# A change to a kernel

A Trainium2 kernel in raw Bass. Each change is traced through the code before it is run; then its result is given, and at the end why.

## The inputs

From the reference program:

~~~python
D_MODEL = 1024
BATCH = 1
SEQ = 1024
DEPTH = 2
N_MIXERS = 3
EPS = 1e-6
D_FF = 4 * D_MODEL
MLSTM_HEADS = 4
MLSTM_DV = D_MODEL // MLSTM_HEADS
MLSTM_DQK = MLSTM_DV // 2
MLSTM_CHUNK = 128
GATE_SOFTCAP = 15.0
MLSTM_QK = MLSTM_HEADS * MLSTM_DQK
MLSTM_IN = 2 * MLSTM_QK + 2 * D_MODEL + 2 * MLSTM_HEADS
DIFF_HEADS = 8
DIFF_DH = D_MODEL // (2 * DIFF_HEADS)
DIFF_DV = 2 * DIFF_DH
Q_BLOCK = 128
ROPE_THETA = 10000.0
SSD_INNER = 2 * D_MODEL
SSD_HEADDIM = 64
SSD_HEADS = SSD_INNER // SSD_HEADDIM
SSD_GROUPS = 8
SSD_STATE = 128
SSD_CONV = 4
SSD_CHUNK = 128
SSD_BC = SSD_GROUPS * SSD_STATE
SSD_CONV_DIM = SSD_INNER + 2 * SSD_BC
SSD_IN = SSD_INNER + SSD_CONV_DIM + SSD_HEADS
kernel_name = 'hybrid_mlstm_diffattn_ssd_trunk'
~~~

The reference program's inputs, by name, type and shape:

~~~text
x: float32 [1, 1024, 1024]
ln_mix: float32 [2, 1024]
ln_mlp: float32 [2, 1024]
w_up: float32 [2, 1024, 4096]
w_down: float32 [2, 4096, 1024]
ln_f: float32 [1024]
mlstm_w_in: float32 [1, 1024, 3080]
mlstm_b_gate: float32 [1, 8]
mlstm_norm: float32 [1, 1024]
mlstm_w_out: float32 [1, 1024, 1024]
diff_w_in: float32 [1, 1024, 3072]
diff_lam: float32 [1, 4, 64]
diff_norm: float32 [1, 128]
diff_w_out: float32 [1, 1024, 1024]
ssd_w_in: float32 [0, 1024, 6176]
ssd_conv_w: float32 [0, 4, 4096]
ssd_conv_b: float32 [0, 4096]
ssd_dt_bias: float32 [0, 32]
ssd_A_log: float32 [0, 32]
ssd_D: float32 [0, 32]
ssd_norm: float32 [0, 2048]
ssd_w_out: float32 [0, 2048, 1024]
~~~

## The kernel

This version passes the check below. Parts that the changes do not touch are left out, as marked.

~~~python
import math
import concourse.bass as bass
from concourse import mybir
from contextlib import ExitStack
import numpy as np
D = 1024
S = 1024
P = 128
NT = D // P
HALF = S // 2
NB = S // P
DFF = 4 * D
MH = 4
# ... lines 14 to 16 left out
EPS = 1e-6
# ... lines 18 to 40 left out
class Chain:
    def __init__(self, engine, sem):
        self.engine, self.sem, self.base, self.n = engine, sem, 0, 0
    def link(self, ins):
        ins.then_inc(self.sem, 1)
        self.n += 1
        self.engine.wait_ge(self.sem, self.base + self.n)
# ... lines 48 to 51 left out
class Feed:
    def __init__(self, do, total):
        self.do, self.total, self.at = do, total, 0
    def __call__(self, n):
        end = min(self.at + n, self.total)
        self.do(self.at, end)
        self.at = end
def trunk(nc, x, ln_mix, ln_mlp, w_up, w_down, ln_f, m_w_in, m_b, m_norm, m_w_out,
# ... lines 60 to 64 left out
    G_MIX = [1, 1 + 24 + 8]
# ... lines 66 to 70 left out
    def tokens(role):
        return 2 - role
# ... lines 73 to 101 left out
    def t_at(layer, unit, t, q):
        return T_LAYER * layer + 8 * ((unit + 1) // 2) + 2 * t + q + 1
    def h_at(layer, c, block, q):
        return 8 * (4 * layer + c) + 2 * block + q + 1
# ... lines 106 to 111 stand in the diff
    for slot in range(3):
        seq = [(layer, c, s_) for layer in range(2) for c in range(1, 4) for s_ in range(STAGES)
               if stage_of(2 * c, s_) % 3 == slot]
        B_LOADS.update({key: 16 * (i + 1) for i, key in enumerate(seq)})
# ... lines 116 to 120 left out
    xs = nc.dram_tensor("xs", [STAGES, P, 2, 4, HALF], f32, kind="Internal").ap()
    with ExitStack() as ctx:
        def sem(name):
            return ctx.enter_context(nc.semaphore(name))
        def sb(name, shape, dt=f32, stack=ctx):
            return stack.enter_context(nc.sbuf_tensor(name, shape, dt))
        h = sb("h", [P, NT, S])
        rstd_bc = sb("rstd_bc", [P, 2, HALF])
        acc = sb("acc", [P, 2, HALF])
        with ExitStack() as s:
            a12d = sb("a12d", [P, 4, HALF], stack=s)
        relu = sb("relu", [P, 2, HALF])
        sq = sb("sq", [P, 2, HALF])
        ident = sb("ident", [P, P])
# ... lines 135 to 137 left out
        gains = sb("gains", [P, 6 * NT + 1])
        again = sb("again", [P, 1])
        gbias = sb("gbias", [36, 2])
        small = sb("small", [P, 12, NB])
# ... lines 142 to 149 left out
        w_hi = sb("w_hi", [P, 2, NT, P], f32r)
        w_lo = sb("w_lo", [P, 2, NT, P], f32r)
# ... lines 152 to 162 left out
        one = ((hi_low, hi_high), (lo_low, lo_high))
        def piece(t, d, half):
            return t[d // 4][:, half, d % 4]
        with ExitStack() as s:
            x_tok = sb("x_tok", [P, NB, D], stack=s)
        with ExitStack() as s:
            m_next = sb("m_next", [P, 4, S], stack=s)
            m_cur = sb("m_cur", [P, 4, S], stack=s)
            mo = sb("mo", [P, 2, S], stack=s)
# ... lines 172 to 200 left out
        def h_block(i, role, q):
            half = tokens(role)
            t = 4 * (i - 1) + 2 * q
            return h[:, t:t + 2, half * HALF:(half + 1) * HALF]
        def flat(t):
            return t.rearrange("p a b -> p (a b)")
        sc, rowsel, rows = sq, relu, flat(acc[:, :, :])
        mv_cur, mk_cur, mq_cur = m_cur[:, 0:2], m_cur[:, 2], m_cur[:, 3]
        kw, em, pm, qs = (cb[:, 2 * j:2 * j + 2] for j in range(4))
        selrow = flat(cb[:, :, :])
        hnf = flat(hn[:, :, :])
        g_z = flat(rowsel[:, :, :])
        g_ti, g_tf, g_ex = (flat(sc[q:q + MH]) for q in (0, 32, 64))
        g_nlf, g_afloor, g_akey, g_astate = (flat(nm[q:q + MH]) for q in (0, 32, 64, 96))
        g_li, g_nb = hnf[0:MH, 0:S], hnf[0:MH, S:2 * S]
        g_m = m_cur[0:MH, 0]
        g_out = m_cur[:, 1]
        gain = gains[:, 0:5 * NT].rearrange("p (e t) -> p e t", t=NT)
        ROW = [0, 2, 1, 3, 4]
        mgain = gains[:, 5 * NT:6 * NT]
        gain_rows = relu[0:6 * NT + 1, 1, 0:P]
        vtok = relu[:, :, :].rearrange("p a b -> p (a b)").rearrange("p (n d) -> p n d", d=P)
        o8 = sq[:, :, :].rearrange("p a b -> p (a b)").rearrange("p (n d) -> p n d", d=P)
# ... lines 224 to 229 stand in the diff
            return (dps if q == 0 else mps)[:, 0:2]
        def out_bank(n, j):
            return [aps[:, j], aps[:, 2 + j], dps[:, j]][n % 3]
        gain_ld, const_ld, cs_ld = sem("gain_ld"), sem("const_ld"), sem("cs_ld")
        gain_done, gain_ready = sem("gain_done"), sem("gain_ready")
        gate_split, z_ready = sem("gate_split"), sem("z_ready")
        gate_ld = sem("gate_ld")
        x_ld = [sem(f"x_ld{d}") for d in range(NT)]
# ... lines 238 to 240 left out
        half_done = sem("half_done")
        evac = sem("evac")
        act_ready = sem("act_ready")
        emit_hi = sem("emit_hi")
# ... lines 245 to 251 left out
        hs_done = sem("hs_done")
        p1_read, p2_read, p5_read, u2_read = sem("p1_read"), sem("p2_read"), sem("p5_read"), sem("u2_read")
        u3_read, p3_read, p4_read = sem("u3_read"), sem("p3_read"), sem("p4_read")
        relu_ready, h_ready = sem("relu_ready"), sem("h_ready")
# ... lines 256 to 262 stand in the diff
        reloaded = [sem("early_reloaded"), sem("late_reloaded")]
        dve_chain, act_chain, pool_chain = sem("dve_chain"), sem("act_chain"), sem("pool_chain")
        lam_sums, lam_exp = sem("lam_sums"), sem("lam_exp")
        gate_act, gate_dve = sem("gate_act"), sem("gate_dve")
# ... lines 267 to 286 left out
        def _(sp):
            def load_panel(g, slot, src):
                if g is not None:
                    sp.wait_ge(w_split, g - 2)
                sp.dma_start(w_raw[:, slot], src).then_inc(w_ld[slot], 16)
            def tiles(w, col):
# ... lines 293 to 301 stand in the diff
                    "e (t p) -> (e t) p", p=P)
                sp.dma_start(gain_rows[row:row + src.shape[0]], src).then_inc(gain_ld, 16)
            gcol0 = 2 * MH * MQ + 2 * D
            sp.wait_ge(const_ok, 1)
            for j in range(2):
# ... lines 307 to 313 stand in the diff
                    g = G_MIX[layer] + 6 * i
                    for p in range(6):
                        if layer == 0:
# ... lines 317 to 322 left out
                        else:
                            w = a_w
                            col = (p % 3) * D + (2 * i + p // 3) * P
# ... lines 326 to 338 stand in the diff
                    six(i)
                w = (m_w_out if layer == 0 else a_w_out)[0]
                for p in range(2):
# ... lines 342 to 353 left out
            def up_block(layer, c, i, j):
                return w_up[layer][512 * (j - 1):512 * j, c * D + 512 * (i - 1):c * D + 512 * i].rearrange(
                    "(t p) n -> p t n", p=P)
            def down_block(layer, c, i, j):
                return w_down[layer][c * D + 512 * (j - 1):c * D + 512 * j, 512 * (i - 1):512 * i].rearrange(
                    "(t p) n -> p t n", p=P)
            def load_a(name, src):
                sp.dma_start(RAW[name][:, :, :], src).then_inc(raw_ld[name], 16)
# ... lines 362 to 373 left out
            def mlp_loads(layer):
                if layer == 0:
                    sp.wait_ge(y_out, 4 * MH)
# ... lines 377 to 382 left out
                sp.wait_ge(half_done, 2 * (G_OUT[layer] + 8))
# ... lines 384 to 387 left out
                sp.wait_ge(act_ready, 16 * (2 * layer + 2))
# ... lines 389 to 439 left out
        def _(pool):
            nc.gpsimd.memset(w_raw[:, 0], 0.0).then_inc(const_ok, 1)
            nc.gpsimd.memset(ident[:, :], 0.0).then_inc(pool_chain, 1)
# ... lines 443 to 446 left out
            nc.gpsimd.affine_select(out=ident[:, :], in_=ident[:, :], compare_op=ALU.not_equal,
# ... lines 448 to 452 left out
            nc.gpsimd.affine_select(out=mask_qk[:, :], in_=mask_qk[:, :], compare_op=ALU.is_ge,
                                    fill=NEG, base=0, pattern=[[-1, P]],
                                    channel_multiplier=1).then_inc(const_ok, 1)
# ... lines 456 to 462 stand in the diff
                                        ones[:, :].unsqueeze(1).broadcast_to([P, NT, P]),
                                        ALU.mult).then_inc(pool_chain, 1)
                pool.wait_ge(pool_chain, 4 + g)
# ... lines 466 to 476 stand in the diff
                    split(start + 2 * i, 1, i + (start + 1) // 2)
                    split(start + 1 + 2 * i, 0, i + (start + 1) // 2)
            def split_early(layer):
                hi, lo = one
                pool.wait_ge(half_done, 2 * G_OUT[layer])
                for t in range(EARLY[layer]):
# ... lines 483 to 489 left out
                    nc.gpsimd.tensor_tensor(rows_[0], rows_[1],
                                            ones[:, :].unsqueeze(1).unsqueeze(1).broadcast_to([P, 2, 4, P]),
                                            ALU.mult).then_inc(y_early_hi, 1)
                    pool.wait_ge(y_early_hi, EARLY[0] * layer + t + 1)
                    nc.gpsimd.tensor_tensor(rows_[2], rows_[1], rows_[0].bitcast(f32),
                                            ALU.subtract).then_inc(y_early, 1)
            def rotate(hd, j):
# ... lines 497 to 501 left out
                nc.gpsimd.tensor_tensor(x, x, partner, ALU.add).then_inc(rot_ready, 1)
# ... lines 503 to 509 left out
            def a_sums(layer, unit):
# ... lines 511 to 519 left out
                for q in range(2):
                    if unit > 0:
                        pool.wait_ge(a_ready, half_stage(layer, unit - 1, 4 if up else 5, q))
                    nc.gpsimd.tensor_tensor(half_of(s_blk, q), half_of(a21, q), half_of(RAW[a22], q),
                                            ALU.add).then_inc(a_added, 1)
                pool.wait_ge(raw_ld["a11"], loaded_at(layer, unit))
                for q in range(2):
                    nc.gpsimd.tensor_tensor(half_of(a21, q), half_of(a11, q), half_of(a21, q),
                                            ALU.subtract).then_inc(a_added, 1)
                for q in range(2):
                    pool.wait_ge(a_ready, half_stage(layer, unit, s1_at, q))
                    nc.gpsimd.tensor_tensor(half_of(s_blk, q), half_of(s_blk, q), half_of(a11, q),
                                            ALU.subtract).then_inc(a_added, 1)
                pool.wait_ge(raw_ld[a12], loaded_at_own(layer, unit // 2))
                for q in range(2):
                    pool.wait_ge(a_ready, half_stage(layer, unit, s2_at, q))
                    nc.gpsimd.tensor_tensor(half_of(s_blk, q), half_of(RAW[a12], q), half_of(s_blk, q),
                                            ALU.subtract).then_inc(a_added, 1)
# ... lines 538 to 559 left out
        def _(pe):
            def half_panel(g, slot, half, hi, lo, ready=None, base=0, hook=None):
                if half == 0:
                    pe.wait_ge(w_split, g)
                pe.wait_ge(evac, 2 * g + half - 1)
                for k in range(NT):
                    if ready is not None:
                        pe.wait_ge(ready, base + emitted(k, half) + 1)
                    rh, rl = piece(hi, k, half), piece(lo, k, half)
                    nc.tensor.matmul(dps[:, half], w_hi[:, slot, k], rh, start=(k == 0), stop=False)
                    nc.tensor.matmul(dps[:, half], w_lo[:, slot, k], rh, start=False, stop=False)
                    last = nc.tensor.matmul(dps[:, half], w_hi[:, slot, k], rl, start=False,
                                            stop=(k == NT - 1))
                    if hook and k == 3:
                        hook()
                last.then_inc(half_done, 1)
            def dense(x_in, g0, slot0, start, end):
                for u in range(start, end):
                    p, half, k = u // 16, (u // 8) % 2, u % 8
                    g, slot = g0 + p, (slot0 + p) % 2
                    if k == 0:
                        if half == 0:
                            pe.wait_ge(w_split, g)
                        pe.wait_ge(evac, 2 * g + half - 1)
                    rh, rl = (piece(t, k, half) for t in x_in)
                    nc.tensor.matmul(dps[:, half], w_hi[:, slot, k], rh, start=(k == 0), stop=False)
                    nc.tensor.matmul(dps[:, half], w_lo[:, slot, k], rh, start=False, stop=False)
                    last = nc.tensor.matmul(dps[:, half], w_hi[:, slot, k], rl, start=False, stop=(k == NT - 1))
                    if k == NT - 1:
                        last.then_inc(half_done, 1)
            def sum_half(half, to=mps):
                for j in range(4 * half, 4 * half + 4):
                    last = nc.tensor.matmul(to[:, 0, j:j + 1], acc[:, half, (j % 4) * P:(j % 4 + 1) * P],
                                            ones[:, 0:1], start=True, stop=True)
# ... lines 594 to 601 stand in the diff
                pe.wait_ge(rstd_ready, e + 1)
                for j in range(NB):
                    last = nc.tensor.matmul(to[:, j // 4, (j % 4) * P:(j % 4 + 1) * P],
                                            rstd[:, j:j + 1].broadcast_to([P, P]), ident[:, :],
                                            start=True, stop=True)
                last.then_inc(bc_done, 1)
            def first_panel(g, e):
                half_panel(g, g % 2, 0, *one, act_ready, 16 * e)
                sum_squares(e)
                half_panel(g, g % 2, 1, *one, act_ready, 16 * e,
                           hook=lambda: broadcast_rstd(e))
            def panels(g, slot0, n, hi, lo, ready=None, base=0, skip=0):
                for p in range(skip, n):
                    for half in range(2):
                        half_panel(g + p, (slot0 + p) % 2, half, hi, lo,
# ... lines 617 to 692 left out
            def out_tile(layer, half, k):
                g, slot, (hi, lo) = G_OUT[layer], G_OUT[layer] % 2, one
                rh, rl = piece(hi, k, half), piece(lo, k, half)
                nc.tensor.matmul(dps[:, half], w_hi[:, slot, k], rh, start=(k == 0), stop=False)
                nc.tensor.matmul(dps[:, half], w_lo[:, slot, k], rh, start=False, stop=False)
                return nc.tensor.matmul(dps[:, half], w_hi[:, slot, k], rl, start=False, stop=(k == NT - 1))
            def early_tile(layer, s, half):
                for k in range(EARLY[layer]):
                    if EARLY_AT[layer][k] != s:
                        continue
                    if k == half == 0:
                        pe.wait_ge(w_split, G_OUT[layer])
                        pe.wait_ge(evac, 2 * G_OUT[layer])
                    pe.wait_ge(y_early, EARLY[0] * layer + k + 1)
                    out_tile(layer, half, k)
            def out_product(layer):
                g = G_OUT[layer]
                for half in range(2):
                    for k in range(EARLY[layer], NT):
                        pe.wait_ge(hid_ready, HID_OUT[layer] + LATE[layer] * half + k - EARLY[layer] + 1)
                        last = out_tile(layer, half, k)
                    last.then_inc(half_done, 1)
# ... lines 715 to 751 stand in the diff
                for c in range(NB):
                    last = nc.tensor.transpose(aps[:, c // 4, (c % 4) * P:(c % 4 + 1) * P],
                                               g_out[:, c * P:(c + 1) * P], ident[:, :])
                last.then_inc(gt_done, 1)
            def mlstm_core(hd, feed, early=lambda s, half: None):
                feed(8)
                pe.wait_ge(rowsel_ready, 2 * hd + 1)
                for half in range(2):
                    last = nc.tensor.matmul(aps[:, half], ones[:, :], rowsel[:, half], start=True, stop=True)
                last.then_inc(rb_done, 1)
                pe.wait_ge(rowsel_ready, 2 * hd + 2)
                for half in range(2):
                    last = nc.tensor.matmul(aps[:, 2 + half], ones[:, :], selrow[:, half * HALF:(half + 1) * HALF],
# ... lines 765 to 824 left out
            def attention_start(hd, feed, first=False):
# ... lines 826 to 832 left out
                pe.wait_ge(evac, 2 * (G_MIX[1] + 3 * hd + 3))
# ... lines 834 to 889 left out
            def out_block(n):
                for j in range(2):
                    if n >= 3:
                        pe.wait_ge(f_out[j], n - 2)
                    for d in range(4):
                        last = nc.tensor.transpose(out_bank(n, j)[:, d * P:(d + 1) * P],
                                                   h[:, 4 * j + d, n * P:(n + 1) * P], ident[:, :])
                    last.then_inc(ft_done, 1)
            pe.wait_ge(p2_read, read_at(1, UNITS - 1, 1))
            pe.wait_ge(act_ready, 16 * 4 + 8)
# ... lines 900 to 902 left out
            pe.wait_ge(act_ready, 16 * 5)
            sum_half(1).then_inc(ss_done, 1)
            for n in range(2, NB):
                out_block(n)
        @block.scalar
        def _(act):
            for j in range(2):
# ... lines 910 to 929 stand in the diff
            ch = Chain(act, act_chain)
            def split_y(layer):
                for half in range(2):
                    if layer == 0:
                        act.wait_ge(y_out, 4 * (MH - 1) + 2 * (half + 1))
                    else:
                        act.wait_ge(oy_out, 2 * (AH - 1) + half + 1)
                    for t in range(EARLY[layer], NT):
                        cut = slice(half * HALF, (half + 1) * HALF)
                        nc.scalar.activation(piece(one[0], t, half), h[:, t, cut], ACT.Copy).then_inc(ysplit, 1)
            def emissions(e, g):
                for d in range(NT):
                    for half in range(2):
                        emit(e, d, half, 16 * e + 2 * d + half,
                             evac, 2 * (g + d) + half + 1)
                    if d >= NT - 2:
                        a_split(e // 2, 0, d - (NT - 2))
            def a_split(layer, unit, j):
# ... lines 948 to 965 left out
                elif a >= 1:
                    act.wait_ge(half_done, 2 * (G_OUT[layer] + 6 + a))
                nc.scalar.activation(kt_view(A_HI[a % 3]), half_of(RAW[name], q), ACT.Copy).then_inc(a_hi, 1)
            def b_split(layer, unit, s, q):
# ... lines 970 to 975 left out
                if unit == 0:
# ... lines 977 to 979 left out
                    if s == 5:
                        for n in range(2):
                            d = 4 + 2 * q + n
                            last = nc.scalar.activation(to[:, n], h_block(2, 2, q)[:, n], ACT.Copy,
                                                        scale=gain[:, ROW[2 * layer + 1], d:d + 1])
# ... lines 985 to 988 left out
                else:
# ... lines 990 to 998 left out
                    src = [h11, h11, h11, h12, h22, h11, h21][s]
                    last = nc.scalar.activation(to, tiles_of(src, q), ACT.Copy)
                last.then_inc(b_hi, 1)
            def minuend(layer, q):
                for n in range(2):
                    d = 2 * q + n
                    last = nc.scalar.activation(a22d[:, d], h_block(1, 2, q)[:, n], ACT.Copy,
                                                scale=gain[:, ROW[2 * layer + 1], d:d + 1])
                last.then_inc(x12_ready, 1)
            def copy_out(layer, unit, s, q):
                act.wait_ge(hs_done, half_stage(layer, unit, s, q))
                if s == 0:
                    nc.scalar.activation(tiles_of(h11, q), x_bank(q), ACT.Copy).then_inc(p1_read, 1)
                elif s == 2:
                    nc.scalar.activation(tiles_of(h22, q), z_bank(q), ACT.Copy).then_inc(p5_read, 1)
                elif s == 3:
                    nc.scalar.activation(tiles_of(h12, q), x_bank(q), ACT.Copy).then_inc(u2_read, 1)
            def square(layer, c, block, q):
# ... lines 1017 to 1021 left out
                nc.scalar.activation(t, t, ACT.Square).then_inc(h_ready, 1)
            def last_emit(layer, n):
# ... lines 1024 to 1026 left out
                cut = slice(half * HALF, (half + 1) * HALF)
# ... lines 1028 to 1031 left out
                else:
                    act.wait_ge(act_ready, 16 * e + n - 1)
# ... lines 1034 to 1046 left out
                nc.scalar.activation(to, h[:, d, cut], ACT.Copy,
                                     scale=gain[:, ROW[e], d:d + 1]).then_inc(emit_hi, 1)
# ... lines 1049 to 1111 left out
                      (6, 1): (10, 16)}.get((s, q), (0, 0))
                for n in range(*at):
                    last_emit(layer, n)
            def mlp(layer):
# ... lines 1116 to 1124 stand in the diff
                                         bias=gbias[32:32 + MH, 1:2]))
            ch.link(nc.scalar.activation(g_ex, g_tf, ACT.Exp, scale=-CAP))
            nc.scalar.activation(g_nlf, g_ex, ACT.Ln, bias=1.0)
            nc.scalar.activation(g_li, g_ti, ACT.Copy, scale=CAP).then_inc(gate_act, 1)
# ... lines 1129 to 1131 left out
            nc.scalar.activation(g_out[32:32 + MH], g_afloor, ACT.Exp)
            nc.scalar.activation(g_out[64:64 + MH], g_akey, ACT.Exp)
            nc.scalar.activation(rows[32:32 + MH], g_astate, ACT.Exp, scale=-1.0)
            nc.scalar.activation(rows[0:MH], g_m, ACT.Copy, scale=-1.0).then_inc(gate_act, 1)
            act.wait_ge(gates_ready, 1)
            def mlstm_core(hd):
                g = G_MIX[0] + 6 * hd
                act.wait_ge(evac, 2 * (g + 6))
                nc.scalar.activation(mo[:, :, :], mo[:, :, :], ACT.Sigmoid).then_inc(sig_ready, 1)
                act.wait_ge(nm_ready, hd + 1)
                for s in range(NB + 1):
                    if s < NB:
# ... lines 1144 to 1148 left out
                        nc.scalar.activation(vt[:, b, 0:MV], aps[:, b, P:3 * P], ACT.Copy).then_inc(v_ready, 1)
# ... lines 1150 to 1153 left out
                    if s >= 1:
# ... lines 1155 to 1157 left out
                        nc.scalar.activation(mps[:, 1, b * MV:(b + 1) * MV], aps[:, 2 + b, 0:MV], ACT.Square,
                                             accum_out=small[:, 3, c:c + 1]).then_inc(num_out, 1)
# ... lines 1160 to 1165 left out
            act.wait_ge(act_ready, 16 * 3)
            act.dma_start(cosb[:, :], cos_t).then_inc(cs_ld, 16)
            act.dma_start(sinb[:, :], sin_t).then_inc(cs_ld, 16)
            def swap_halves(hd, j):
                act.wait_ge(evac, 2 * (G_MIX[1] + 3 * hd + j + 1))
                for q, r in enumerate([32, 0, 96, 64]):
                    act.dma_start(swap[32 * q:32 * q + 32, j], a_next[r:r + 32, j]).then_inc(swapped[j], 16)
            def split_q(hd):
                act.wait_ge(rot_ready, 2 * hd + 1)
                for c in range(2):
                    nc.scalar.activation(q_hi[MAP[c], c], a_next[MAP[c], 0], ACT.Copy).then_inc(qk_hi, 1)
            def split_k(hd):
                act.wait_ge(rot_ready, 2 * hd + 2)
                for c in range(2):
                    nc.scalar.activation(k_st[MAP[c], c], a_next[MAP[c], 1], ACT.Copy).then_inc(qk_hi, 1)
# ... lines 1181 to 1187 left out
            def exponentials(hd, m):
                n, w = 8 * hd + m, P * (m + 1)
                for c in range(2):
# ... lines 1191 to 1193 left out
                    nc.scalar.activation(ee[:, c, 0:w], flat(aps[:, 2 * c:2 * c + 2])[:, 0:w],
                                         ACT.Exp, bias=small[:, 7 + c, m:m + 1],
                                         accum_out=small[:, 9 + c, m:m + 1]).then_inc(exp_done, 1)
# ... lines 1197 to 1203 left out
            def attention_core(hd, more):
                for s in range(1, NB + 1):
# ... lines 1206 to 1208 left out
                    for t in range(BATCHES[m]):
# ... lines 1210 to 1214 left out
                        nc.scalar.activation(at[:, 3 * t:3 * t + k],
                                             mps[:, u % 2, 0:k * P].rearrange("p (n d) -> p n d", d=P),
                                             ACT.Copy).then_inc(t_out, 1)
# ... lines 1218 to 1224 left out
                    nc.scalar.activation(o8[:, m], mps[:, 0, 3 * P:4 * P], ACT.Copy,
                                         scale=small[:, 11, m:m + 1])
                    nc.scalar.activation(acc[:, b, 0:P], mps[:, 0, 3 * P:4 * P], ACT.Square,
                                         scale=small[:, 11, m:m + 1],
                                         accum_out=small[:, 3, m:m + 1]).then_inc(o_out, 1)
# ... lines 1230 to 1246 left out
            for n in range(NB):
                act.wait_ge(ft_done, 2 * n + 2)
                nc.scalar.activation(fout[:, n, HALF:D], out_bank(n, 1), ACT.Copy,
                                     scale=rstd[:, n:n + 1]).then_inc(f_out[1], 1)
        @block.vector
        def _(dve):
            ch = Chain(dve, dve_chain)
# ... lines 1254 to 1264 stand in the diff
                    nc.vector.scalar_tensor_tensor(ring[:, 1, d % 4], h[:, d, cut], gain[:, ROW[e], d:d + 1],
                                                   ring[:, 0, d % 4].bitcast(f32), ALU.mult,
                                                   ALU.subtract).then_inc(b_ready, 1)
            def rsqrt(v, y, t):
                ch.link(nc.vector.tensor_scalar(y.bitcast(i32), v.bitcast(i32), -0.5, float(0x5F3759DF),
                                                ALU.mult, ALU.add))
                for step in range(3):
                    ch.link(nc.vector.tensor_tensor(t, y, y, ALU.mult))
                    ch.link(nc.vector.scalar_tensor_tensor(t, t, -0.5, v, ALU.mult, ALU.mult))
                    last = nc.vector.scalar_tensor_tensor(y, t, 1.5, y, ALU.add, ALU.mult)
                    if step < 2:
# ... lines 1276 to 1283 stand in the diff
                    nc.vector.tensor_copy(rstd_bc[:, 0], aps[:, 0])
                    ch.link(nc.vector.tensor_copy(rstd_bc[:, 1], aps[:, 1]))
            def take(g, half, dst, scale=1.0):
                dve.wait_ge(half_done, 2 * g + half + 1)
                nc.vector.scalar_tensor_tensor(dst, dps[:, half], scale, rstd_bc[:, half], ALU.mult,
                                               ALU.mult).then_inc(evac, 1)
            def add_h(g, d, half):
                cut = slice(half * HALF, (half + 1) * HALF)
                dve.wait_ge(half_done, 2 * g + half + 1)
                nc.vector.tensor_tensor(h[:, d, cut], h[:, d, cut], dps[:, half:half + 1] if
                                        isinstance(d, bass.DynSlice) else dps[:, half],
                                        ALU.add).then_inc(evac, 1)
            def split_y(layer):
                hi, lo = one
                for half in range(2):
                    for t in range(EARLY[layer], NT):
                        n = LATE[layer] * half + t - EARLY[layer]
                        cut = slice(half * HALF, (half + 1) * HALF)
                        dve.wait_ge(ysplit, 2 * LATE[0] * layer + n + 1)
                        nc.vector.tensor_tensor(piece(lo, t, half), h[:, t, cut],
                                                piece(hi, t, half).bitcast(f32),
                                                ALU.subtract).then_inc(hid_ready, 1)
            def out_product(layer):
                nc.vector.memset(acc[:, :, :], 0.0)
                for d in range(NT):
                    late = d >= EARLY[layer]
                    dve.wait_ge(reloaded[late], 16 * sum((LATE if late else EARLY)[:layer + 1]))
# ... lines 1311 to 1315 left out
            def a_rest(layer, unit, j):
# ... lines 1317 to 1323 left out
                nc.vector.tensor_tensor(kt_view(A_LO[a % 3]), half_of(RAW[name], q),
                                        kt_view(A_HI[a % 3]).bitcast(f32), ALU.subtract).then_inc(a_ready, 1)
            def b_rest(layer, unit, s, q):
# ... lines 1327 to 1337 left out
                else:
                    src = (a22d if s == 4 else h21) if unit == 0 else [h11, h11, h11, h12, h22, h11, h21][s]
# ... lines 1340 to 1375 left out
            def up_add(layer, unit, s, q):
                dve.wait_ge(hs_done, half_stage(layer, unit, s, q))
                n = read_at(layer, unit, q)
                if s == 1:
                    dve.wait_ge(p1_read, n)
                    t = tiles_of(h11, q)
                    nc.vector.tensor_tensor(t, t, z_bank(q), ALU.add).then_inc(p2_read, 1)
                elif s == 4:
                    dve.wait_ge(p5_read, n)
                    t = tiles_of(h22, q)
                    nc.vector.tensor_tensor(t, t, x_bank(q), ALU.add).then_inc(u3_read, 1)
                elif s == 5:
                    dve.wait_ge(u2_read, n)
                    t = tiles_of(h12, q)
                    nc.vector.tensor_tensor(t, t, z_bank(q), ALU.add).then_inc(p3_read, 1)
# ... lines 1391 to 1408 left out
            def down_add(layer, unit, s, q):
# ... lines 1410 to 1412 left out
                src = (x_bank if s in (0, 2, 3, 5) else z_bank)(q)
                to = h_block(i, role, q)
                nc.vector.tensor_tensor(to, to, src, ALU.add).then_inc(read, 1)
# ... lines 1416 to 1418 left out
            def mlp_rstd(layer):
                dve.wait_ge(bc_done, 2 * layer + 2)
                ch.link(nc.vector.tensor_copy(rstd_bc[:, :, :], mps[:, 0:2]))
                nc.vector.memset(acc[:, :, :], 0.0).then_inc(bc_read, 1)
# ... lines 1423 to 1516 left out
            def last_emit(layer, n):
                e = 2 if layer == 0 else 4
                role, j, t = ORDER[n]
                d, half = 4 * j + t, tokens(role)
                cut = slice(half * HALF, (half + 1) * HALF)
                dve.wait_ge(emit_hi, 16 * e + n + 1)
                if n > 0:
                    dve.wait_ge(act_ready, 16 * e + n)
                add = nc.vector.tensor_tensor(acc[:, half], acc[:, half], a11[:, n % 2], ALU.add)
                if e == 4:
                    add.then_inc(act_ready, 1)
                else:
                    nc.vector.scalar_tensor_tensor(piece(one[1], d, half), h[:, d, cut], gain[:, ROW[e], d:d + 1],
                                                   piece(one[0], d, half).bitcast(f32), ALU.mult,
                                                   ALU.subtract).then_inc(act_ready, 1)
            def last_emits(layer, s, q):
                at = {(4, 0): (0, 2), (4, 1): (2, 4), (5, 0): (4, 6), (5, 1): (6, 8), (6, 0): (8, 10),
                      (6, 1): (10, 14)}.get((s, q), (0, 0))
                for n in range(*at):
                    last_emit(layer, n)
            def mlp(layer):
# ... lines 1538 to 1567 stand in the diff
                for u in range(start, end):
                    if u % 8 == 7:
                        (dst, scale), half = dsts[u // 16], (u // 8) % 2
                        take(G_MIX[0] + 6 * hd + u // 16, half, dst[:, half * HALF:(half + 1) * HALF], scale)
            for half in range(2):
                z = g_z[0:32 + MH, half * HALF:(half + 1) * HALF]
                nc.vector.tensor_tensor(z, z, rstd_bc[0:32 + MH, half], ALU.mult).then_inc(z_ready, 1)
# ... lines 1575 to 1579 left out
            ch.link(nc.vector.tensor_tensor(pairs[:, 0:64], lam[:, 0], lam[:, 1], ALU.mult))
            ch.link(nc.vector.tensor_tensor(pairs[:, 64:128], lam[:, 2], lam[:, 3], ALU.mult))
            nc.vector.tensor_reduce(lamc[:, 2:4], pairs.rearrange("p (a b) -> p a b", a=2),
                                    AX.X, ALU.add).then_inc(lam_sums, 1)
            nc.vector.tensor_scalar(again[:, 0:1], gains[:, 6 * NT:6 * NT + 1], 1.0 - LAM_INIT, None, ALU.mult)
# ... lines 1585 to 1599 left out
            for c in range(NB):
# ... lines 1601 to 1605 left out
                end = slice((c + 1) * P - 1, (c + 1) * P)
# ... lines 1607 to 1611 left out
            nc.vector.tensor_tensor(g_afloor, g_nb, g_m, ALU.subtract).then_inc(gate_dve, 1)
# ... lines 1613 to 1618 left out
            nc.vector.memset(small[:, 0, 0:1], 0.0).then_inc(gates_ready, 1)
            def mlstm_core(hd, feed):
                dve.wait_ge(evac, 2 * (G_MIX[0] + 6 * hd + 4))
# ... lines 1622 to 1638 left out
                for s in range(NB + 1):
# ... lines 1640 to 1649 left out
                    if s >= 1:
                        c, n, b = s - 1, 8 * hd + s - 1, (s - 1) % 2
                        dve.wait_ge(n_done, n + 1)
                        nc.vector.scalar_tensor_tensor(st[:, 1 - b], st[:, b],
                                                       sc[:, c // 4, (c % 4 + 1) * P - 1:(c % 4 + 1) * P],
                                                       mps[:, 0, 0:MV + 1], ALU.mult,
                                                       ALU.add).then_inc(st_ready, 1)
# ... lines 1657 to 1676 left out
                for half in range(2):
                    for j in range(2):
                        cut = slice(half * HALF, (half + 1) * HALF)
                        nc.vector.scalar_tensor_tensor(h[:, ds(2 * hd + j, 1), cut].rearrange("p a b -> p (a b)"),
                                                       aps[:, 2 * j + half], mgain[:, ds(2 * hd + j, 1)],
                                                       mo[:, j, cut], ALU.mult, ALU.mult).then_inc(y_out, 1)
# ... lines 1683 to 1728 left out
            def combine(hd, m):
# ... lines 1730 to 1735 left out
                nc.vector.scalar_tensor_tensor(ee[:, 0, 0:w], ee[:, 1, 0:w], small[:, 1, m:m + 1],
                                               ee[:, 0, 0:w], ALU.mult, ALU.add).then_inc(comb_ready, 1)
            def attention_core(hd, feed, more, plan=FEED_AT):
# ... lines 1739 to 1755 left out
                for half in range(2):
                    nc.vector.tensor_scalar(flat(h[:, ds(hd, 1), half * HALF:(half + 1) * HALF]),
                                            mps[:, half], again[:, 0:1], None, ALU.mult).then_inc(oy_out, 1)
# ... lines 1759 to 1801 left out
~~~

## The check

Each version is built for the chip and then run in the instruction-level simulator with its race detector on. The run must end, and the outputs must be finite and agree with the reference within bounds. A version can fail by a data race, a semaphore race, a deadlock, NaN or inf, wrong values, a read of memory that it has not written, or a refusal by the build. The simulator fills memory that was never written with NaN and refuses most reads of bytes that still belong to an earlier tile.

## Change 1, to the kernel above

~~~diff
--- before.py
+++ after.py
@@ -106,6 +106,12 @@
     def relu_at(layer, c, block, q):
         return 6 * (4 * layer + c) + 2 * block + q + 1
     ORDER = [(role, j, t) for role in (2, 1) for j in (1, 0) for t in range(4)]
+    H_FIRST = [0, 4]
+    def h_copied(eng, n):
+        if n in H_FIRST:
+            eng.wait_ge(h_first, H_FIRST.index(n) + 1)
+        else:
+            eng.wait_ge(h_rest, sum(j not in H_FIRST for j in range(n + 1)))
     def emitted(d, half):
         return 8 * half + (4 if d < 4 else 0) + d % 4
     B_LOADS = {}
@@ -224,6 +230,13 @@
         dps = ctx.enter_context(nc.psum_tensor("dps", [P, 2, HALF], f32))
         aps = ctx.enter_context(nc.psum_tensor("aps", [P, 4, HALF], f32))
         mps = ctx.enter_context(nc.psum_tensor("mps", [P, 2, HALF], f32))
+        def x_pair(n):
+            b = 2 * (n % 2)
+            return aps[:, b:b + 2].rearrange("p a (k c) -> p (a k) c", c=P)
+        def x_scaled_at(n):
+            return (sq if n % 2 == 0 else acc)[:, :, :].rearrange("p a (k c) -> p (a k) c", c=P)
+        def token_piece(t, n, j):
+            return t[j][:, n // 4, :, (n % 4) * P:(n % 4 + 1) * P]
         def x_bank(q):
             return aps[:, 2 * q:2 * q + 2]
         def z_bank(q):
@@ -256,7 +269,8 @@
         bc_read = sem("bc_read")
         y_early_hi, y_early = sem("y_early_hi"), sem("y_early")
         ysplit = sem("ysplit")
-        xt_done, xt_copied, x_added = sem("xt_done"), sem("xt_copied"), sem("x_added")
+        xt_done, x_scaled, x_squared = sem("xt_done"), sem("x_scaled"), sem("x_squared")
+        h_first, h_rest = sem("h_first"), sem("h_rest")
         ss_done = sem("ss_done")
         rstd_ready, bc_done = sem("rstd_ready"), sem("bc_done")
         spilled = sem("spilled")
@@ -293,9 +307,8 @@
                 return w[:, ds(col, P)].rearrange("(t p) n -> p t n", p=P)
             x_v = x[0].rearrange("(n p) d -> p n d", p=P)
             def load_x(start, end):
-                for d in range(start, end):
-                    sp.dma_start(x_tok[:, :, d * P:(d + 1) * P],
-                                 x_v[:, :, d * P:(d + 1) * P]).then_inc(x_ld[d], 16)
+                for n in range(start, end):
+                    sp.dma_start(x_tok[:, n], x_v[:, n]).then_inc(x_ld[n], 16)
             load_x(0, 1)
             for row, src in ((0, ln_mix), (2 * NT, ln_mlp), (4 * NT, ln_f), (5 * NT, m_norm), (6 * NT, a_norm)):
                 src = src.rearrange("(t p) -> t p", p=P) if len(src.shape) == 1 else src.rearrange(
@@ -307,7 +320,7 @@
                 sp.dma_start(w_raw[:, 0, :, 32 * j:32 * j + MH],
                              m_w_in[0][:, gcol0 + MH * j:gcol0 + MH * (j + 1)]
                              .rearrange("(t p) n -> p t n", p=P)).then_inc(gate_ld, 16)
-            load_x(1, 3)
+            load_x(1, 4)
             m_w, a_w = m_w_in[0], a_w_in[0]
             def mixer_loads(layer):
                 def six(i, first=False):
@@ -326,13 +339,17 @@
                         slot = (G_MIX[layer] + p) % 2
                         if first and layer == 0 and p < 2:
                             if p == 1:
-                                load_x(3, NT)
+                                load_x(4, NB)
                                 sp.wait_ge(gate_split, 1)
                             load_panel(None, slot, tiles(w, col))
                         else:
                             load_panel(g + p, slot, tiles(w, col))
                         if first and p == 1:
-                            sp.wait_ge(act_ready, 32 * layer + 16)
+                            if layer == 0:
+                                sp.wait_ge(h_first, len(H_FIRST))
+                                sp.wait_ge(h_rest, NB - len(H_FIRST))
+                            else:
+                                sp.wait_ge(act_ready, 48)
                             sp.dma_start(hspill, h[:, :, :]).then_inc(spilled, 16)
                 six(0, True)
                 with sp.Fori(1, 4) as i:
@@ -456,7 +473,7 @@
             def split(g, slot, use, first=False):
                 pool.wait_ge(w_ld[slot], 16 * use)
                 if not first:
-                    pool.wait_ge(half_done, 2 * (g - 1))
+                    pool.wait_ge(half_done, 3 if isinstance(g, int) and g == 2 else 2 * (g - 1))
                 if isinstance(g, int) and g in (G_MIX[1], G_MIX[1] + 1):
                     pool.wait_ge(hs_done, half_stage(0, UNITS - 1, 6, 0) - (1 if slot else 0))
                 nc.gpsimd.tensor_tensor(w_hi[:, slot], w_raw[:, slot],
@@ -466,11 +483,6 @@
                 nc.gpsimd.tensor_tensor(w_lo[:, slot], w_raw[:, slot], w_hi[:, slot].bitcast(f32),
                                         ALU.subtract).then_inc(w_split, 1)
             split(1, 1, 1, first=True)
-            for n in range(2, 2 * NT):
-                pool.wait_ge(emit_hi, n + 1)
-                if n >= 4:
-                    pool.wait_ge(x_added, n - 3)
-                nc.gpsimd.tensor_tensor(acc[:, n % 2], acc[:, n % 2], sq[:, n % 2], ALU.add).then_inc(x_added, 1)
             split(2, 0, 1)
             def pairs(start, end):
                 with pool.Fori(0, (end - start) // 2) as i:
@@ -594,8 +606,6 @@
                 return last
             def sum_squares(e, to=mps):
                 pe.wait_ge(act_ready, 16 * (e + 1))
-                if e == 0:
-                    pe.wait_ge(x_added, 2 * (NT - 1))
                 sum_half(0, to)
                 sum_half(1, to).then_inc(ss_done, 1)
             def broadcast_rstd(e, to=aps):
@@ -715,37 +725,37 @@
                 panels(g, g % 2, 2, *one, skip=1)
                 with pe.Fori(1, 4) as i:
                     panels(g + 2 * i, g % 2, 2, *one)
+            def x_transposes(n):
+                if n >= 2:
+                    pe.wait_ge(x_scaled, n - 1)
+                    h_copied(pe, n - 2)
+                pe.wait_ge(x_ld[n], 16)
+                for d in range(NT):
+                    last = nc.tensor.transpose(x_pair(n)[:, d], x_tok[:, n, d * P:(d + 1) * P], ident[:, :])
+                last.then_inc(xt_done, 1)
+            def gate_half(half, hook=None):
+                pe.wait_ge(act_ready, 8 * (half + 1))
+                for d in range(NT):
+                    rh, rl = (piece(v, d, half) for v in one)
+                    nc.tensor.matmul(dps[:, half], w_hi[:, 0, d], rh, start=(d == 0), stop=False)
+                    nc.tensor.matmul(dps[:, half], w_lo[:, 0, d], rh, start=False, stop=False)
+                    last = nc.tensor.matmul(dps[:, half], w_hi[:, 0, d], rl, start=False, stop=(d == NT - 1))
+                    if hook and d == 3:
+                        hook()
+                last.then_inc(half_done, 1)
             pe.wait_ge(const_ok, 4)
-            for s in range(NT + 2):
-                if s < NT:
-                    d, b = s, 2 * (s % 2)
-                    if d >= 2:
-                        pe.wait_ge(xt_copied, 2 * (d - 1))
-                    pe.wait_ge(x_ld[d], 16)
-                    for n in range(NB):
-                        last = nc.tensor.transpose(aps[:, b + n // 4, (n % 4) * P:(n % 4 + 1) * P],
-                                                   x_tok[:, n, d * P:(d + 1) * P], ident[:, :])
-                    last.then_inc(xt_done, 1)
-                if s == 0:
-                    pe.wait_ge(gain_ld, 16 * 5)
-                    n_rows = 6 * NT + 1
-                    nc.tensor.transpose(mps[:, 1, 0:n_rows], gain_rows,
-                                        ident[0:n_rows, 0:n_rows]).then_inc(gain_done, 1)
-                if s >= 2:
-                    d = s - 2
-                    if d == 0:
-                        pe.wait_ge(gate_split, 1)
-                    for half in range(2):
-                        pe.wait_ge(act_ready, 2 * d + half + 1)
-                        rh, rl = (piece(v, d, half) for v in one)
-                        nc.tensor.matmul(dps[:, half], w_hi[:, 0, d], rh, start=(d == 0), stop=False)
-                        nc.tensor.matmul(dps[:, half], w_lo[:, 0, d], rh, start=False, stop=False)
-                        last = nc.tensor.matmul(dps[:, half], w_hi[:, 0, d], rl, start=False,
-                                                stop=(d == NT - 1))
-                        if d == NT - 1:
-                            last.then_inc(half_done, 1)
-            sum_squares(0)
-            half_panel(G_MIX[0], G_MIX[0] % 2, 0, *one, hook=lambda: broadcast_rstd(0))
+            x_transposes(0)
+            pe.wait_ge(gain_ld, 16 * 5)
+            n_rows = 6 * NT + 1
+            nc.tensor.transpose(mps[:, 1, 0:n_rows], gain_rows, ident[0:n_rows, 0:n_rows]).then_inc(gain_done, 1)
+            for n in range(1, 6):
+                x_transposes(n)
+            pe.wait_ge(gate_split, 1)
+            gate_half(0)
+            for n in range(6, NB):
+                x_transposes(n)
+            half_panel(G_MIX[0], G_MIX[0] % 2, 0, *one)
+            gate_half(1, hook=lambda: broadcast_rstd(0))
             half_panel(G_MIX[0], G_MIX[0] % 2, 1, *one)
             def gate_transposes():
                 pe.wait_ge(gate_act, 2)
@@ -910,20 +920,13 @@
                 act.dma_start(gbias[32 * j:32 * j + MH, 0:1],
                               m_b[0, MH * j:MH * (j + 1)].rearrange("(p t) -> p t", t=1)).then_inc(const_ld, 16)
             act.dma_start(lam[:, :, :], a_lam[0].partition_broadcast(P)).then_inc(const_ld, 16)
-            act.wait_ge(gain_ready, 1)
             def emit(e, d, half, n, ready, value):
                 cut = slice(half * HALF, (half + 1) * HALF)
                 act.wait_ge(ready, value)
-                if e == 0 and n >= 4:
-                    act.wait_ge(x_added, n - 3)
-                elif e > 0:
-                    act.wait_ge(act_ready, n - 1)
+                act.wait_ge(act_ready, n - 1)
                 src = h[:, d, cut]
-                last = nc.scalar.activation((acc if e == 0 and d == 0 else sq)[:, half], src, ACT.Square)
-                if e == 0:
-                    last = nc.scalar.activation(piece(one[0], d, half), src, ACT.Copy,
-                                                scale=gain[:, ROW[e], d:d + 1])
-                elif half == tokens(1):
+                last = nc.scalar.activation(sq[:, half], src, ACT.Square)
+                if half == tokens(1):
                     last = nc.scalar.activation(b_ring[d // 4][:, 0, d % 4], src, ACT.Copy,
                                                 scale=gain[:, ROW[e], d:d + 1])
                 last.then_inc(emit_hi, 1)
@@ -1116,9 +1119,19 @@
                 for c in range(4):
                     up(layer, c)
                     down(layer, c)
-            for d in range(NT):
-                for half in range(2):
-                    emit(0, d, half, 2 * d + half, xt_copied, 2 * d + half + 1)
+            for n in range(NB):
+                act.wait_ge(x_ld[n], 16)
+                if n >= 2:
+                    act.wait_ge(x_squared, n - 1)
+                nc.scalar.activation(mo[:, n % 2], x_tok[:, n], ACT.Square,
+                                     accum_out=small[:, 3, n:n + 1]).then_inc(x_squared, 1)
+                if n not in H_FIRST:
+                    act.wait_ge(xt_done, n + 1)
+                    nc.scalar.activation(h[:, :, n * P:(n + 1) * P], x_pair(n), ACT.Copy).then_inc(h_rest, 1)
+                act.wait_ge(x_scaled, n + 1)
+                for j in range(2):
+                    nc.scalar.activation(token_piece(one[0], n, j), x_scaled_at(n)[:, 4 * j:4 * j + 4],
+                                         ACT.Copy).then_inc(emit_hi, 1)
             act.wait_ge(z_ready, 3)
             ch.link(nc.scalar.activation(g_ti, g_z[0:MH], ACT.Tanh, scale=1.0 / CAP, bias=gbias[0:MH, 1:2]))
             ch.link(nc.scalar.activation(g_tf, g_z[32:32 + MH], ACT.Tanh, scale=1.0 / CAP,
@@ -1254,11 +1267,6 @@
             def emit(e, d, half, n):
                 cut = slice(half * HALF, (half + 1) * HALF)
                 dve.wait_ge(emit_hi, n + 1)
-                if e == 0:
-                    nc.vector.scalar_tensor_tensor(piece(one[1], d, half), h[:, d, cut], gain[:, ROW[e], d:d + 1],
-                                                   piece(one[0], d, half).bitcast(f32), ALU.mult,
-                                                   ALU.subtract).then_inc(act_ready, 1)
-                    return
                 nc.vector.tensor_tensor(acc[:, half], acc[:, half], sq[:, half], ALU.add).then_inc(act_ready, 1)
                 if half == tokens(1):
                     ring = b_ring[d // 4]
@@ -1276,8 +1284,12 @@
                         ch.link(last)
                 return last
             def norm(e, sums=mps):
-                dve.wait_ge(ss_done, e + 1)
-                ch.link(nc.vector.tensor_scalar(small[:, 0], sums[:, 0, 0:NB], 1.0 / D, EPS, ALU.mult, ALU.add))
+                if e == 0:
+                    dve.wait_ge(x_squared, NB)
+                else:
+                    dve.wait_ge(ss_done, e)
+                ch.link(nc.vector.tensor_scalar(small[:, 0], small[:, 3] if e == 0 else sums[:, 0, 0:NB],
+                                                1.0 / D, EPS, ALU.mult, ALU.add))
                 rsqrt(small[:, 0], rstd[:, :], small[:, 1]).then_inc(rstd_ready, 1)
                 if e in (0, 2):
                     dve.wait_ge(bc_done, e + 1)
@@ -1538,30 +1550,38 @@
                 for c in range(4):
                     up(layer, c)
                     down(layer, c)
-            for s in range(NT + 1):
-                if s < NT:
-                    dve.wait_ge(xt_done, s + 1)
-                    for half in range(2):
-                        nc.vector.tensor_copy(h[:, s, half * HALF:(half + 1) * HALF],
-                                              aps[:, 2 * (s % 2) + half]).then_inc(xt_copied, 1)
-                if s == 0:
-                    dve.wait_ge(gain_done, 1)
-                    nc.vector.tensor_copy(gains[:, :], mps[:, 1, 0:6 * NT + 1]).then_inc(gain_ready, 1)
+            def x_rest(n):
+                dve.wait_ge(emit_hi, 2 * n + 2)
+                for j in range(2):
+                    nc.vector.tensor_tensor(token_piece(one[1], n, j), x_scaled_at(n)[:, 4 * j:4 * j + 4],
+                                            token_piece(one[0], n, j).bitcast(f32),
+                                            ALU.subtract).then_inc(act_ready, 1)
+            dve.wait_ge(gain_done, 1)
+            nc.vector.tensor_copy(gains[:, :], mps[:, 1, 0:6 * NT + 1]).then_inc(gain_ready, 1)
+            dve.wait_ge(gain_ready, 1)
+            for n in range(NB):
+                dve.wait_ge(xt_done, n + 1)
+                nc.vector.tensor_tensor(x_scaled_at(n), x_pair(n),
+                                        gain[:, ROW[0]].unsqueeze(2).broadcast_to([P, NT, P]),
+                                        ALU.mult).then_inc(x_scaled, 1)
+                if n in H_FIRST:
+                    nc.vector.tensor_copy(h[:, :, n * P:(n + 1) * P], x_pair(n)).then_inc(h_first, 1)
+                if n == 0:
                     dve.wait_ge(gate_ld, 32)
                     ch.link(nc.vector.tensor_copy(w_hi[:, 0], w_raw[:, 0]))
                     nc.vector.tensor_tensor(w_lo[:, 0], w_raw[:, 0], w_hi[:, 0].bitcast(f32),
                                             ALU.subtract).then_inc(gate_split, 1)
-                    dve.wait_ge(gain_ready, 1)
-                if s >= 1:
-                    for half in range(2):
-                        emit(0, s - 1, half, 2 * (s - 1) + half)
-            for half in range(2):
-                dve.wait_ge(half_done, half + 1)
-                last = nc.vector.tensor_copy(g_z[0:32 + MH, half * HALF:(half + 1) * HALF],
-                                             dps[0:32 + MH, half])
-                last.then_inc(evac, 1)
+                if n >= 1:
+                    x_rest(n - 1)
+            x_rest(NB - 1)
+            def gate_take(half):
+                dve.wait_ge(half_done, 2 * half + 1)
+                nc.vector.tensor_copy(g_z[0:32 + MH, half * HALF:(half + 1) * HALF],
+                                      dps[0:32 + MH, half]).then_inc(evac, 1)
+            gate_take(0)
+            norm(0)
+            gate_take(1)
             dve.wait_ge(evac, 2)
-            norm(0)
             def mlstm_takes(hd, start, end):
                 dsts = [(m_next[:, 0], 1.0), (m_next[:, 1], 1.0), (m_next[:, 2], 1.0),
                         (m_next[:, 3], MQ ** -0.5), (mo[:, 0], 1.0), (mo[:, 1], 1.0)]
~~~

### Trace

1. Hunks in order.
 - Adds `H_FIRST = [0, 4]` and `h_copied`, on `h_first`/`h_rest`.
 - Adds views: `x_pair(n)` (aps banks 0,1 or 2,3), `x_scaled_at(n)` (sq or acc), `token_piece`.
 - Drops `xt_copied` and `x_added`; adds `x_scaled`, `x_squared`, `h_first`, `h_rest`.
 - SP loads `x_tok` by token block n (0; 1..3; 4..7); the layer 0 spill waits on the h semaphores.
 - Pool: split(2) waits half_done 3; the sum loop goes.
 - PE: no `sum_squares(0)`; `x_transposes`, `gate_half` and a new panel order.
 - ACT: squares into `mo` with sums in `small[:, 3]`, six h copies, hi pieces.
 - DVE: scaled tiles, two h copies, lo pieces, `gate_take`, and `norm(0)` from `small`.

2. Transposes. For n>=2 PE waits `x_scaled` n-1 and `h_copied(pe, n - 2)`. n=2 waits x_scaled 1, h_first 1; n=3 waits x_scaled 2, h_rest 1; n=6 waits x_scaled 5, h_first 2; n=7 waits x_scaled 6, h_rest 4 (blocks 1, 2, 3, 5). Each reused bank pair therefore has both readers finished before PE overwrites it. Eight fp32 blocks of 128 fill exactly two 2 KiB banks.

3. Indices. `x_tok[:, n]` holds tokens 128n+p, one per partition. Transposing its slice d gives features d by those tokens, stored at `x_pair(n)[:, d]`. The h copy writes `h[:, :, n*P:(n+1)*P]`. `token_piece(t, n, j)` is `t[j][:, n // 4, :, ...]` and receives features 4j..4j+3; `piece` reads `t[d // 4][:, half, d % 4]`. The layouts agree. `small[:, 3, n]` is the token sum in the [P, NB] layout that the broadcast takes from `rstd[:, j]`.

4. Scaled buffers, two slots. DVE writes slot n%2 in trip n. Trip 2 overwrites sq: `x_rest(0)` ran in trip 1 after emit_hi 2, so both ACT reads of block 0 are done, and DVE's own reads of it were issued earlier in trip 1. Trip 7 overwrites acc after `x_rest(5)` in trip 6, which waited emit_hi 12. Reading after writing: ACT waits `x_scaled` n+1, and `x_rest(n)` waits emit_hi 2n+2, which follows that wait. This closes for first, middle and last trips.

5. Is `mo` free as scratch? `x_tok` is 32 KiB per partition in a stack that closes before `m_next` (16), `m_cur` (16) and `mo` (8) are allocated. If the two stacks start at one base, `mo` lies at 32..40 KiB, past `x_tok`. Squares alternate its halves, with x_squared n-1 before reuse. The DVE takes that later write `m_next` and `mo` follow norm(0), which waited x_squared 8, and xt_done 8 came earlier in DVE's loop. The last `x_tok` readers are thus finished.

6. Gate and panel counts. act_ready rises by 2 per block: 8 covers tokens 0..511, 16 all of them, matching the later `16*e` bases. half_done runs gate0=1, panel0=2, gate1=3, panel1=4. `gate_take(0)` waits 1 and `gate_take(1)` waits 3. Panel half 0 waits evac 2*1+0-1=1, before overwriting `dps[:, 0]`; panel half 1 waits evac 2. `take(1, 0)` waits 3, later than necessary but safe; `take(1, 1)` waits 4. Pool's split(2) overwrites slot 0 of w_hi, last read by gate1: its special wait of 3 is exactly that completion.

7. Deadlock? `gate_half(0)` stands after transposes 0..5 and needs act_ready 8 from `x_rest(3)`, in DVE trip 4, which needs xt_done 5. That is available. Transposes 6 and 7 follow and let DVE finish. `gate_half(1)` calls the broadcast in mid-group and waits rstd_ready; DVE reaches norm(0) after `gate_take(0)`, and needs only x_squared 8. It then waits bc_done 1, which the hook posts, and only then asks for half_done 3. SP issues load_x(4..7) and both first panels before its h waits. No cycle.

8. The broadcast writes aps banks 0,1, last holding block 6. rstd_ready follows DVE's read of block 6. ACT's copy of block 6 precedes the ACT instructions behind emit_hi 14 and x_squared 8 in its strict FIFO, as the Trainium skill's PSUM page describes that queue; DVE waited for both. The interleaved group sits in `dps[:, 1]`, another bank, so its bits are not cleared.

9. Removed waits. ACT lost `gain_ready`, but its first use of gain comes after x_scaled, which DVE incremented after waiting gain_ready. DVE waits gain_done before reading `mps[:, 1]`. With `sum_squares(0)` gone, norm(e) waits ss_done e: increments for e=1,2,3 and the final one give 4 for e=4. Spill: h_first 2 plus h_rest 6 covers all eight blocks. Pool's lost emit_hi wait is covered by half_done 3.

10. Operand rules. The DVE multiply has one PSUM input and a stride-0 SBUF gain; ACT reads two PSUM banks and writes strided fp32 h. Copies into the f32r hi pieces match the prior form. Nothing illegal appears.

11. Do ACT and DVE meet in a bank? For n=1, 2, 3, 5, 6, 7, ACT after `act.wait_ge(xt_done, n + 1)` copies `x_pair(n)`, while DVE after the same count multiplies from it. Nothing orders the two. The Trainium skill's PSUM page says even two reads by different engines on one bank and quadrant collide on silicon. Both only read, so no byte's value depends on their order: it is a bank conflict, not a conflicting write. The printed lines do not show whether the checker flags read with read.

12. Weighing. Counts, layouts, reuse and progress all close. The riskiest new access is the shared ACT/DVE read of `x_pair(n)`; against overwriting it closes with `h_copied(pe, n - 2)` beside the x_scaled wait, but as a bank conflict it stays open. A conventional memory race needs a write, and none is unordered here. The forecast is a pass, with the PSUM read conflict the likeliest failure.

Verdict before the run: it passes the check (chance of passing: 64 in 100).

### Result

The version failed with a data race.

~~~text
PsumBankConflict: PSUM bank conflict (core 0): Activation READ(aps) and the earlier DVE READ(aps) both use PSUM bank 4, partitions 0-31, and nothing orders them: the earlier instruction is DVE instruction #6 and engine Activation is only synchronized with DVE instructions through #2.
Prior Instruction I-12958 : DVE TensorTensor wait:S[xt_done]>=2 out=[dt.float32@acc_set:[[1024, 128], [1, 1024]]] in=[dt.float32@aps_set+1024:[[2048, 128], [1, 1024]], dt.float32@gains_set:[[49, 128], [1, 8], [0, 128]]] op=AluOpType.mult  update:S[x_scaled]++1
Current Instruction I-10702 : ACT Activation wait:S[xt_done]>=2 out=[dt.float32@h_set+128:[[8192, 128], [1024, 8], [1, 128]]] in=[dt.float32@aps_set+1024:[[2048, 128], [1, 1024]], 0, 1, 0] func=ActivationFunctionType.Copy  update:S[h_rest]++1
~~~

## Trying a fix

Step 11 found this: I-12958, the DVE multiply, and I-10702, ACT's `h_rest` copy, both read block 1 in `aps` (bank 4) after `xt_done` 2, unordered. ACT's copy must follow `x_scaled` n+1; moving that existing wait up covers all six copied blocks.

~~~diff
--- before.py
+++ after.py
@@ -1126,8 +1126,8 @@
                 nc.scalar.activation(mo[:, n % 2], x_tok[:, n], ACT.Square,
                                      accum_out=small[:, 3, n:n + 1]).then_inc(x_squared, 1)
+                act.wait_ge(x_scaled, n + 1)
                 if n not in H_FIRST:
                     act.wait_ge(xt_done, n + 1)
                     nc.scalar.activation(h[:, :, n * P:(n + 1) * P], x_pair(n), ACT.Copy).then_inc(h_rest, 1)
-                act.wait_ge(x_scaled, n + 1)
                 for j in range(2):
                     nc.scalar.activation(token_piece(one[0], n, j), x_scaled_at(n)[:, 4 * j:4 * j + 4],
~~~

`x_scaled` n+1 completes with the DVE multiply, its only read of those six bank pairs, so ACT reads afterwards; PE still waits for both before refilling. No cycle appears: the multiply of block n needs `xt_done`, never ACT's copy of block n. Counts and memory are unchanged. The chief risk is a second fault hidden behind this early stop, such as `mo` scratch or the aps reuse by the broadcast. Chance of passing: 83 in 100.

The patched version failed with a data race.

~~~text
RaceCondition: Single-core race (core 0)
WRITE(sq) without proper synchronization with prior op READ(sq) which is DVE instruction #7, but this WRITE is only synchronized with DVE instructions through #4.
Prior Instruction I-12960 : DVE TensorTensor wait:S[emit_hi]>=2 out=[dt.float32r@one_lo0_set:[[4096, 128], [512, 4], [1, 128]]] in=[dt.float32@sq_set:[[1024, 128], [1, 512]], dt.float32@one_hi0_set:[[4096, 128], [512, 4], [1, 128]]] op=AluOpType.subtract  update:S[act_ready]++1
Current Instruction I-12963 : DVE TensorTensor wait:S[xt_done]>=3 out=[dt.float32@sq_set:[[1024, 128], [1, 1024]]] in=[dt.float32@aps_set:[[2048, 128], [1, 1024]], dt.float32@gains_set:[[49, 128], [1, 8], [0, 128]]] op=AluOpType.mult  update:S[x_scaled]++1
~~~

### A second try, on top of the first

The first fault is gone and another that it hid now shows. I-12960 is the first subtraction of `x_rest(0)`, DVE instruction #7, which reads `sq` and increments `act_ready`. I-12963 is the multiply of trip 2, waiting `xt_done` 3 and writing `sq` again. DVE waits for its own work only through #4, the `ch.link` in trip 0. Issue order is not completion: step 4 closed this reuse by issue order alone, on the change's new loop with two buffers. Trip n must wait for both subtractions of block n-2. Through that block `act_ready` has received 2*(n-1) increments, exactly those DVE has issued by then. One wait before the multiply covers `sq` in even trips and the same slip on `acc` in odd ones.

~~~diff
--- before.py
+++ after.py
@@ -1561,4 +1561,6 @@
             dve.wait_ge(gain_ready, 1)
             for n in range(NB):
+                if n >= 2:
+                    dve.wait_ge(act_ready, 2 * (n - 1))
                 dve.wait_ge(xt_done, n + 1)
                 nc.vector.tensor_tensor(x_scaled_at(n), x_pair(n),
~~~

Trip 2 waits 2, trip 3 waits 4 and trip 7 waits 12, each reached by subtractions already issued, so there is no deadlock, and later increments of `act_ready` follow the wait. ACT's reads of the slot are covered by `emit_hi` inside `x_rest`. ACT's `mo` halves already have such a wait. After the loop, `half_done` 3 brings DVE past `act_ready` 16. A later reuse in left-out lines or another hidden fault remains the risk. Chance of passing: 77 in 100.

The patched version passed the check.

The run confirms that both orders satisfy the checker; the patched version was not run on a chip. The patch cures both faults. ACT's copy of a block no longer overlaps DVE's multiply of that block, and DVE's next multiply into a slot cannot start before `x_rest(n - 2)` completes. Neither wait takes back a part of the change. ACT's remaining `xt_done` wait is redundant, since `x_scaled` n+1 already implies it.

## Why change 1 failed

Two rules decide the runs. The first stands on the Trainium skill's PSUM page: two engines on one bank and quadrant collide, reads against reads included. On trn2, ScalarE and VectorE reads that overlapped raised the error on every measured execute and mostly returned wrong data, so the change as first made would go wrong on a chip if the two overlap. Before the change DVE alone copied `aps` to `h`, and ACT then read `h`.

The second is the checker's: a compute instruction that overwrites bytes which an earlier one of its engine has read, and does not itself read them, as the multiply of trip 2 here, must first be ordered after that read's completion by a wait or an explicit drain, the wait for instance on the read's own semaphore or through another engine that waited for it. The engine's own issue order does not count. The message comes from the simulator; no run here shows that a chip would go wrong at this reuse. Before the change these buffers had that order from `x_added`. ACT waited for n-3 before it squared into a half again, and Pool, not DVE, did the sums.

The trace in hindsight. Step 11 found the exact pair and recalled that the skill page counts two reads as a collision. It then left open whether the checker "flags read with read". Step 12 set the finding aside with "A conventional memory race needs a write", although the page's rule has no write condition. Step 11's reason, "no byte's value depends on their order", is also false on a chip, where readers that collide mostly get wrong data. Its next words, "none is unordered here", are false too, and so is "reuse" among the things that it says close: the multiply of trip 2 writes `sq` with no wait that follows the read by `x_rest(0)`. The finding of step 11 should have decided the forecast.

Step 4 missed the fault that the first run hid. It covered ACT's reads with a semaphore, but for DVE's own it was content that they "were issued earlier in trip 1". Step 5 shows the test it should have applied: there ACT's reuse of its `mo` halves is closed by `x_squared` n-1, a completion count of ACT's own work. The counts for `h_rest`, `half_done`, `evac` and `act_ready` stand on recount.

To carry over. When a change lets two of TensorE, ScalarE and VectorE access one PSUM bank and quadrant, look for a wait that orders the two, even where both only read, because on trn2 a read against a read there is a collision. One producer semaphore that both wait for does not order them. When one engine rewrites a scratch slot that it has read, with an instruction that does not itself read the slot, look for a wait or an explicit drain that follows the completion of that read, directly or through another engine, because issue order alone does not satisfy the check.
